# A change to a kernel

A Trainium2 kernel in raw Bass. Each change is traced through the code before it is run; then its result is given, and at the end why.

## The inputs

From the reference program:

~~~python
D_MODEL = 1024
BATCH = 1
SEQ = 512
DEPTH = 2
N_MIXERS = 2
NORM_EPS = 1e-6
GDN_K_HEADS = 8
GDN_V_HEADS = 16
GDN_HEAD_K = 128
GDN_HEAD_V = 128
GDN_CONV = 4
GDN_CHUNK = 64
GDN_QK = GDN_K_HEADS * GDN_HEAD_K
GDN_V = GDN_V_HEADS * GDN_HEAD_V
GDN_CONV_DIM = 2 * GDN_QK + GDN_V
GDN_PROJ = GDN_CONV_DIM + GDN_V + 2 * GDN_V_HEADS
SC_WIDTH = 2 * D_MODEL
SC_CONV = 3
SC_PROJ = 4 * SC_WIDTH
N_GDN_LAYERS = (DEPTH + 1) // 2
N_SC_LAYERS = DEPTH // 2
DEPTH_2 = 1
NSA_WIDTH = D_MODEL // 2
POOL_WIDTH = D_MODEL // 4
SGU_WIDTH = D_MODEL // 4
MIX_WIDTH = NSA_WIDTH + POOL_WIDTH + SGU_WIDTH
NSA_HEADS = 8
NSA_KV_GROUPS = 2
HEADS_PER_GROUP = NSA_HEADS // NSA_KV_GROUPS
HEAD_DIM = NSA_WIDTH // NSA_HEADS
KV_WIDTH = NSA_KV_GROUPS * HEAD_DIM
GATE_WIDTH = NSA_HEADS * 3
CMP_STRIDE = 16
CMP_LEN = 2 * CMP_STRIDE
CMP_HIDDEN = 2 * HEAD_DIM
SEL_BLOCK = 64
SEL_TOPK = 16
N_LOCAL_SEL = 2
SEL_RATIO = SEL_BLOCK // CMP_STRIDE
SEL_AGG = (1.0, 2.0, 2.0, 2.0, 1.0)
WINDOW = 512
def setup_inputs(seed=0):
    out = dict(first_inputs(seed))
    for name, value in second_inputs(seed + 1).items():
        if name != "x":
            out[name + "_2"] = value
    return out
def setup_inputs(seed=0):
    import zlib
    import numpy as np
    out = dict(_drawn_inputs(seed))
    spreads = {}
    factors = {'rel_bias_2': 3.515,
     'cmp_pos_2': 3.424,
     'cmp_b1_2': 41.045,
     'cmp_b2_2': 24.021,
     'sgu_norm_g_2': 2.728,
     'sgu_norm_b_2': 44.515,
     'conv_b_2': 8.0}
    for name, (base, spread) in spreads.items():
        noise = np.random.default_rng([zlib.crc32(name.encode()), seed]).standard_normal(out[name].shape)
        drawn = base * np.exp(spread * noise) if base else spread * noise
        out[name] = __import__('jax').numpy.asarray(drawn.astype(out[name].dtype))
    for name, factor in factors.items():
        out[name] = (out[name] * factor).astype(out[name].dtype)
    return out
~~~

## The kernel

This version passes the check below. Parts that the changes do not touch are left out, as marked.

~~~python
import itertools
import numpy as np
import concourse.bass as bass
from concourse import mybir
from contextlib import ExitStack
S = 512
D = 1024
P = 128
KD = D // P
NT = S // P
EPS = 1e-6
NEG = -1.0e30
KH, VH = 8, 16
# ... lines 14 to 30 left out
SLOT = 2048
def shape_constants():
    i = np.arange(P)
    row, col = i[:, None], i[None, :]
    parts = [np.eye(P), row <= col, np.where(row <= col, 0.0, NEG)]
# ... lines 36 to 54 left out
class Tally:
    def __init__(self, eng, sem):
        self.eng, self.sem, self.base, self.n = eng, sem, 0, 0
    def did(self, ins):
        ins.then_inc(self.sem, 1)
        self.n += 1
        return self.now()
# ... lines 62 to 67 left out
        self.base, self.n = self.start + i * per, 0
    def leave(self, times):
        assert self.n == self.per, (self.sem, self.n)
        self.base, self.n = self.start + times * self.per, 0
def build(nc, x, pre_norm_w, post_norm_w, gdn_w_in, gdn_conv_w, gdn_A_log, gdn_dt_bias, gdn_norm_w, gdn_w_out,
# ... lines 73 to 80 left out
    with ctx:
# ... lines 82 to 87 left out
        xT = sb("xT", P, KD, S)[:, :].rearrange("p (k s) -> p k s", k=KD)
        ring = sb("ring", P, 2, SLOT)[:, :].rearrange("p (r w) -> p r w", r=2)
        w_hi, w_lo = [sbr(n, 2 * SLOT).rearrange("p (r w) -> p r w", r=2) for n in ("w_hi", "w_lo")]
        h_hi, h_lo = [sbr(n, KD * S).rearrange("p (k s) -> p k s", k=KD) for n in ("h_hi", "h_lo")]
# ... lines 92 to 98 left out
        rs = sb("rs", P, S)
        sq = sb("sq", P, 2, S)[:, :].rearrange("p (r s) -> p r s", r=2)
# ... lines 101 to 104 left out
        ones = masks[:, 10, :]
        ARENA = 24160
        arena = sb("arena", P, ARENA)
        psum = [ctx.enter_context(nc.psum_tensor(f"bank{n}", [P, S], F32)) for n in range(8)]
# ... lines 109 to 123 left out
        PRE = [lambda k: cols[:, 4, k:k + 1], lambda k: cols[:, 4, 8 + k:9 + k],
               lambda k: cols[:, 4, 32 + k:33 + k], lambda k: cols[:, 4, 48 + k:49 + k], lambda k: cols[:, 4, 72 + k:73 + k]]
        POST = [lambda k: cols[:, 4, 16 + k:17 + k], lambda k: cols[:, 4, 24 + k:25 + k],
# ... lines 127 to 136 left out
        h_hi_ready = sem("h_hi_ready")
        ws_ready, ws_hi_ready = sem("ws_ready"), sem("ws_hi_ready")
        chunk_done = sem("chunk_done")
        act_out, dve_out = sem("act_out"), sem("dve_out")
        square_ready = sem("square_ready")
        square_used = sem("square_used")
        rms_ready = sem("rms_ready")
        h_ready = sem("h_ready")
        x_ready = sem("x_ready")
        act_step = sem("act_step")
# ... lines 147 to 211 left out
        y_T, _ = cut(VH * S, KD, S)
# ... lines 213 to 399 left out
        mem_v, at = cut(at, MT, D)
        mem_rows, at = cut(at, MT, D)
# ... lines 402 to 404 left out
        mem_junk = mem_T.rearrange("p k m -> p (k m)")[:, 0:D]
# ... lines 406 to 419 left out
        out_rows_sb, _ = cut(0, NT, D)
# ... lines 421 to 426 left out
        last_rows, _ = cut(NT * D, NT, D)
        row_sums, row_factors = small[:, 20:24], small[:, 24:28]
        x_bank = lambda n: psum[(0, 2)[n % 2]][:, :]
        y_bank = lambda n: psum[(1, 3, 6)[n % 3]][:, :]
# ... lines 431 to 436 stand in the diff
            (0, 0, gdn_conv_w[0].rearrange("t (c p) -> (t c) p", p=P), 128),
            (1, 0, sc_conv_w[0].rearrange("t (c p) -> (t c) p", p=P), 48),
# ... lines 439 to 446 left out
        for n, w in enumerate((mix_norm_pre_2, mix_norm_post_2, mem_norm_pre_2, mem_norm_kv_2, mem_norm_post_2,
# ... lines 448 to 458 left out
        def _(sp):
            st = {"n": 0}
            def slot_free(n):
                if n < 2:
                    return
                last = plan[n - 2]
                if last["kind"] == "split":
                    sp.wait_ge(split_ready, last["splits"])
                elif last["kind"] == "raw":
                    sp.wait_ge(chunk_done, last["read"])
                else:
                    sp.wait_ge(hid_done, 1 + (last["kind"] == "cmp1"))
# ... lines 471 to 480 left out
            wide = lambda n: (lambda r: r[:, 0:n * KD].rearrange("p (k c) -> p k c", k=KD))
# ... lines 482 to 614 left out
        def _(pe):
# ... lines 616 to 652 left out
            def chunk3(slot, c, at=None, release=False, tiles=range(KD), tile_wait=None):
                b = take_bank(at)
                product3(psum[b][:, :], lambda k: w_hi[:, slot, k * 256 + c:k * 256 + c + P],
                         lambda k: w_lo[:, slot, k * 256 + c:k * 256 + c + P],
                         lambda k: h_hi[:, k, :], lambda k: h_lo[:, k, :], release, tiles, tile_wait).then_inc(chunk_done, 1)
            def spare_chunk(slot, c, b, sums=False):
                product3(psum[b][:, :], lambda k: w_hi[:, slot, k * 256 + c:k * 256 + c + P],
                         lambda k: w_lo[:, slot, k * 256 + c:k * 256 + c + P],
                         lambda k: h_hi[:, k, :], lambda k: h_lo[:, k, :],
                         tile_wait=lambda k: norm_sum() if sums and k == KD // 2 else None).then_inc(chunk_done, 1)
                st["chunk"] += 1
            def rows3(t, w, n, c=0, b=None):
# ... lines 665 to 668 left out
                tok_t = slice(t * P, (t + 1) * P)
                product3(psum[b][:, 0:n], lambda k: h_hi[:, k, tok_t], lambda k: h_lo[:, k, tok_t],
                         lambda k: w[0](k)[:, c:c + n], lambda k: w[1](k)[:, c:c + n]).then_inc(chunk_done, 1)
            def norm_sum():
# ... lines 673 to 695 stand in the diff
                        later = [take_bank(None) for _ in range(2)]
                        slab1 = next_slab()
                        half_tile(slab1, later, 0)
                        continue
                    half_tile(slab1, later, k + (k > 4))
                    pe.wait_ge(h_ready, parts + k + 1)
                    low_products(slab, first, k)
                    if k == 4:
                        half_tile(slab1, later, 5)
                for n in range(KD + 1, 2 * KD):
                    half_tile(slab1, later, n)
                    if summed and n == 2 * KD - 2:
                        norm_sum()
            def half_tile(slab, banks, n):
                k, side = n // 2, n % 2
                b, w = banks[side], slice(k * 256 + P * side, k * 256 + P * side + P)
                pe.matmul(psum[b][:, :], w_hi[:, slab, w], h_hi[:, k, :], start=(k == 0), stop=False)
                pe.matmul(psum[b][:, :], w_hi[:, slab, w], h_lo[:, k, :], start=False, stop=False)
# ... lines 714 to 724 stand in the diff
                    mm = pe.matmul(psum[b][:, :], w_hi[:, slab, w], h_lo[:, k, :], start=False, stop=(k == KD - 1))
                    if k == KD - 1:
                        mm.then_inc(chunk_done, 1)
            def out_tile(tiles, a, pair, k, sides=(0, 1)):
                kt, last = min(KD, tiles - KD * a), (tiles - 1) // KD
                if k == 0 and sides[0] == 0:
                    st["slab"] = next_slab()
# ... lines 732 to 738 left out
                for side in sides:
                    o, w = psum[2 * pair + side][:, :], slice(k * 256 + P * side, k * 256 + P * side + P)
                    pe.matmul(o, w_hi[:, st["slab"], w], h_hi[:, k, :], start=(a == 0 and k == 0), stop=False)
                    pe.matmul(o, w_hi[:, st["slab"], w], h_lo[:, k, :], start=False, stop=False)
                    mm = pe.matmul(o, w_lo[:, st["slab"], w], h_hi[:, k, :], start=False, stop=(a == last and k == kt - 1))
                    if k == kt - 1:
                        mm.then_inc(chunk_done, 1)
                if pair == 3 and a < last and k < kt - 1:
# ... lines 747 to 749 left out
            def wide_out(tiles, summed=True):
                passes = (tiles + KD - 1) // KD
                for a in range(passes):
                    for pair in range(4):
                        for sides in ((0,), (1,)) if (a, pair) == (passes - 1, 3) else ((0, 1),):
# ... lines 755 to 761 stand in the diff
            pe.wait_ge(ident_in, 32)
            pe.transpose(psum[0][:, S - P:S - P + 16], par_rows[0:16, 4, :], ident[0:16, 0:16]).then_inc(turned, 1)
            pe.wait_ge(turned_used, 1)
# ... lines 765 to 772 left out
            def first_pair():
                slab = plan[0]["pair"]
                st["n"] += 1
                banks = [take_bank(None) for _ in range(2)]
                part = lambda w, n, k: w[:, slab, k * 256 + P * n:k * 256 + P * n + P]
                def high(n, k):
                    pe.matmul(psum[banks[n]][:, :], part(w_hi, n, k), h_hi[:, k, :], start=(k == 0), stop=False)
                    pe.matmul(psum[banks[n]][:, :], part(w_hi, n, k), h_lo[:, k, :], start=False, stop=False)
                pe.wait_ge(w_hi_ready, plan[0]["splits"])
                for k in range(KD):
                    pe.wait_ge(h_ready, k + 1)
# ... lines 784 to 789 left out
                for n in range(2):
                    for k in range(KD):
                        mm = pe.matmul(psum[banks[n]][:, :], part(w_lo, n, k), h_hi[:, k, :], start=False, stop=(k == KD - 1))
# ... lines 793 to 797 left out
            def token_logits():
                pe.wait_ge(ws_ready, 1)
                product3(psum[4][0:32, :], lambda k: ws_hi[:, k, :], lambda k: ws_lo[:, k, :],
                         lambda k: h_hi[:, k, :], lambda k: h_lo[:, k, :]).then_inc(ba_done, 1)
# ... lines 802 to 1014 left out
            def x_tiles_back(parts):
                for j, k in enumerate(parts):
# ... lines 1017 to 1026 left out
            for pair in range(4):
# ... lines 1028 to 1031 left out
                    x_tiles_back((4 * pair - 8, 4 * pair - 7))
                for sides in ((0,), (1,)) if pair == 3 else ((0, 1),):
                    for k in range(KD):
# ... lines 1035 to 1042 stand in the diff
                if n < 7:
                    spare_chunk(sc_slab, P * (n % 2), n, sums=(n == 4))
                else:
                    chunk3(sc_slab, P)
            sc_out_count = taken(plan[SC0 - 1]["end"])[1] - 1
            def sc_chunks(i, last=False):
                for n in range(8):
                    if n % 2 == 0:
                        pe.wait_ge(split_ready, plan[SC0]["splits"] + 4 * i + 4 + n // 2)
                    chunk3(n // 2 % 2, P * (n % 2), at=(sc_out_count + 8 * i + n + 5, n % 4), release=last and n == 7)
            for i in passes(pe, SC // 256 - 2):
                sc_chunks(i)
            sc_chunks(SC // 256 - 2, last=True)
# ... lines 1056 to 1058 left out
            slab = lambda pos, c: (lambda k: ring[:, pos, k * 256 + c:k * 256 + c + P])
            wide3 = lambda pos: [lambda k, w=w: w[:, pos, k * 256:k * 256 + 256] for w in (w_hi, w_lo)]
# ... lines 1061 to 1072 left out
            def pool_product(c):
                for f in range(2):
                    r = slice(64 * f, 64 * f + 64)
# ... lines 1076 to 1078 left out
            pe.wait_ge(*taken(plan[MIX0 - 1]["end"] - 1))
            for qi in range(NT):
                for h in range(ATT_H):
# ... lines 1082 to 1094 stand in the diff
            for t in range(1, NT):
                rows3(t, wide3(pos), 256, b=row_banks[t])
            pe.wait_ge(*taken(row_chunks))
# ... lines 1098 to 1107 left out
            product3(psum[b][0:24, :], lambda k: ws_hi[:, k, 0:24], lambda k: ws_lo[:, k, 0:24],
                     lambda k: h_hi[:, k, :], lambda k: h_lo[:, k, :]).then_inc(chunk_done, 1)
# ... lines 1110 to 1144 left out
            def value_rows(t):
                if t >= 2:
                    pe.wait_ge(act_out, v_rows_out + t - 2)
# ... lines 1148 to 1192 left out
            def pair_values(s, u):
# ... lines 1194 to 1197 left out
                if pair == 0:
                    pe.wait_ge(act_out, v_rows_out + NT - 1)
# ... lines 1200 to 1269 left out
            pe.wait_ge(h_ready, 32)
# ... lines 1271 to 1309 left out
                        chunk(lambda t: mem_v[:, t, HD * h + P * c:HD * h + P * c + P], MT, lambda t: mem_probT[:, 2 * (h % 2) + t, :], S)
            mem_slab = next_slab()
            chunk3(mem_slab, 0, tile_wait=lambda k: pe.wait_ge(*taken(head_chunk[k])))
# ... lines 1313 to 1321 stand in the diff
                    pe.wait_ge(split_ready, plan[FF1 + 2 + v]["splits"] + 2 * jj)
                    for s in range(2):
                        chunk3(v, P * s, at=(up_out_count + 4 * jj + 2 * v + s + 1, (FF0 + 2 * v + s) % 4), release=last and v + s == 2)
# ... lines 1325 to 1331 left out
            for jj in passes(pe, FK // 2 - 3):
                up_chunks(jj + 1)
            up_chunks(FK // 2 - 2, last=True)
# ... lines 1335 to 1341 stand in the diff
                for j in range(4):
                    mm = pe.transpose(x_bank(n)[:, j * P:(j + 1) * P], xT[:, 4 * (n // NT) + j, n % NT * P:(n % NT + 1) * P], ident)
                mm.then_inc(x_back_done, 1)
# ... lines 1345 to 1355 left out
            pe.wait_ge(square_used, base + KD - 1)
            for t in range(NT):
                pe.matmul(psum[5][:, t:t + 1], rs[:, t * P:(t + 1) * P], ones[:, 0:1], start=True, stop=True)
            pe.wait_ge(square_ready, base + KD)
            for t in range(NT):
                mm = pe.matmul(psum[4][:, t:t + 1], sq[:, (KD - 1) % 2, t * P:(t + 1) * P], ones[:, 0:1], start=True, stop=True)
# ... lines 1362 to 1366 left out
        def _(act):
            own = Tally(act, act_step)
            st = {"chunk": 0, "layer": 0, "used": 0}
            def logs_and_exps():
                act.preload_act_table_set("natural_log_exp_and_others")
            def split_hi(n, arrived=None, used=None, split=None):
# ... lines 1373 to 1379 left out
                act.activation(w_hi[:, plan[n]["pair"], :], ring[:, n % 2, :], ACT.Copy).then_inc(w_hi_ready, 1)
            def split_hi_half(n):
                act.wait_ge(slot_in[n % 2], plan[n]["arrived"])
                act.wait_ge(chunk_done, plan[n - 2]["end"] - 1)
                act.activation(side_of(w_hi[:, plan[n]["pair"], :], 0), side_of(ring[:, n % 2, :], 0), ACT.Copy).then_inc(w_hi_ready, 1)
            def inverse_rms(bank, out_, scale, done, tmp=None):
                own.did(act.activation(out_, bank, ACT.Ln, bias=eps, scale=scale))
# ... lines 1387 to 1396 stand in the diff
                    bank = psum[k if wide else n % 4][:, :]
                    if k % 2 == 0:
                        ahead(k // 2)
                    if k == KD - 2 and early is not None:
                        split_hi(early)
# ... lines 1402 to 1413 stand in the diff
                act.activation(h_hi[:, k, :], source, ACT.Copy).then_inc(out_hi, 1)
            def next_tiles(first, a, tiles, source, ready):
                for k in range(min(KD, tiles - KD * a)):
# ... lines 1417 to 1419 left out
                    else:
                        act.wait_ge(chunk_done, plan[first + 4 * a - 1]["end"])
                    out_high(k, source[:, KD * a + k, :], ready, KD * a + k + 1)
            def first_tiles(first, tiles, source, ready):
                for k in tiles:
                    if k < KD - 1:
                        st["used"] += 1
                        act.wait_ge(tile_used, st["used"])
                    else:
# ... lines 1429 to 1437 stand in the diff
                act.wait_ge(sum_done, st["layer"])
                inverse_rms(psum[7][:, :], rs[:, :], 1.0 / D, rms_ready)
            for m, row, src, n in sorted(par[:9], key=lambda p: p[0] != 4):
# ... lines 1441 to 1443 left out
            for t in range(NT):
                if t < NT - 1:
                    act.wait_ge(x_in[t], 16)
                    act.activation(x_scaled_rows[:, t, :], x_rows[:, t, :], ACT.Square, accum_out=ssq[:, 0, t:t + 1]).then_inc(x_summed, 1)
                act.wait_ge(x_summed, t + 1)
                own.did(act.activation(ssq[:, 1, t:t + 1], ssq[:, 0, t:t + 1], ACT.Ln, bias=eps, scale=1.0 / D))
                own.settle()
                act.activation(ssq[:, 1, t:t + 1], ssq[:, 1, t:t + 1], ACT.Exp, scale=-0.5).then_inc(x_rstd, 1)
            split_hi(0)
            act.wait_ge(turned_used, 1)
            for k in range(KD):
                act.wait_ge(x_turned, k + 1)
                act.activation(h_hi[:, k, :], psum[k][:, :], ACT.Copy, scale=PRE[0](k)).then_inc(h_hi_ready, 1)
# ... lines 1457 to 1460 left out
            for m, n in enumerate((128, 54, 88, 88, 88)):
# ... lines 1462 to 1494 left out
            def projected(g, n):
                c = st["chunk"]
                act.wait_ge(chunk_done, c + 1)
                if n < 8:
                    dst, channel_tile = conv_of(g, n)
                    act.activation(dst, psum[c % 4][:, :], ACT.Copy, scale=GCONV(TAPS - 1, channel_tile)).then_inc(act_out, 1)
                else:
                    if g == 0 and n == 8:
                        act.wait_ge(table_stored, 32)
                    act.activation(z_of(g, n - 8), psum[c % 4][:, :], ACT.Silu).then_inc(act_out, 1)
# ... lines 1505 to 1507 left out
            def table_copy(n):
                act.wait_ge(table_done, n + 1)
                act.activation(table[0:ATT_H, n // 2, 512 * (n % 2):512 * (n % 2) + 512], psum[6 + n % 2][0:ATT_H, :], ACT.Copy,
                               scale=(1.0, -1.0)[n // 2]).then_inc(table_out, 1)
# ... lines 1512 to 1538 left out
            def out_roots(g):
# ... lines 1540 to 1542 left out
                act.activation(ssq[:, 1, :], ssq[:, 1, :], ACT.Exp, scale=-0.5).then_inc(l2_rms, 1)
# ... lines 1544 to 1550 left out
            def query_sums(g, j):
                act.wait_ge(q_turned, 2 * g + j + 1)
                for t in range(NT):
                    rows = psum[2 + j][:, t * P:(t + 1) * P]
                    act.activation(rows, rows, ACT.Square, accum_out=square_sums(g)[:, 4 * j + t:4 * j + t + 1]).then_inc(q_summed, 1)
# ... lines 1556 to 1559 left out
            for g in range(GROUPS):
# ... lines 1561 to 1575 left out
                act.activation(roots, logs, ACT.Exp, scale=0.5).then_inc(key_logs, 1)
# ... lines 1577 to 1607 left out
                parts = (lambda v: v, lambda v: v.rearrange("p (t b c) -> p t b c", t=NT, b=2)[:, :, :, 0:32],
                         lambda v: v.rearrange("p (t c) -> p t c", t=NT)[:, :, 0:64])
                for lv in range(DEEP):
# ... lines 1611 to 1619 left out
                    for h in range(HG):
# ... lines 1621 to 1624 left out
                        act.activation(parts[lv](level_P(h))[lower_rows], parts[lv](psum[4 + h][:, :])[lower_rows], ACT.Copy,
                                       scale=-1.0).then_inc(p_ready, 1)
# ... lines 1627 to 1661 left out
            def x_tiles_back(c):
                for k in {3: range(4), 5: range(4, KD)}.get(c, ()):
                    act.wait_ge(x_back_done, k + 1)
                    act.activation(xT[:, k, :], psum[2 * (k // 4) + k % 2][:, :], ACT.Copy).then_inc(x_back, 1)
# ... lines 1666 to 1709 left out
            def out_of_bank(dst, func=ACT.Copy, scale=1.0, bank=None):
                c = st["chunk"]
                act.wait_ge(chunk_done, c + 1)
                act.activation(dst, psum[c % 4 if bank is None else bank][0:dst.shape[0], 0:dst.shape[1]], func, scale=scale).then_inc(act_out, 1)
# ... lines 1714 to 1751 left out
            act.activation(gate_T[0:24, :], gate_T[0:24, :], ACT.Exp, scale=-1.0).then_inc(gate_scaled, 1)
# ... lines 1753 to 1756 left out
            act.activation(small[:, 5:9], small[:, 5:9], ACT.Exp, scale=-0.5).then_inc(rstd_ready, 1)
# ... lines 1758 to 1769 left out
            def value_rows(t):
                act.wait_ge(chunk_done, st["chunk"] + 1)
                act.activation(att_v[:, t, :], psum[6 + t % 2][:, 0:256], ACT.Copy, scale=rs_col(t)).then_inc(act_out, 1)
# ... lines 1773 to 1778 left out
            def raise_head(s, p, f):
# ... lines 1780 to 1782 left out
                act.activation(e, e, ACT.Exp, bias=neg_max(m, f), scale=-1.0, accum_out=pair_sums(m)[:, f:f + 1]).then_inc(prob_ready, 1)
# ... lines 1784 to 1818 left out
            act.activation(small[:, 1:3], small[:, 1:3], ACT.Exp, scale=-0.5).then_inc(mem_rstd, 1)
            def mem_beside(k):
                if 3 <= k < 7:
                    for j in (2 * k - 6, 2 * k - 5):
                        act.wait_ge(mem_turned, j + 1)
                        act.activation(mem_T[:, j, :], psum[4 + j % 2][:, 0:MEM], ACT.Copy, scale=KVW(j)).then_inc(mem_turned_out, 1)
            def mem_keys(c):
                n = plan[MEM0 - 1]["end"] + c
                act.wait_ge(chunk_done, n + 1)
                act.activation(mem_k[:, c, :], psum[n % 4][:, 0:MEM], ACT.Copy).then_inc(act_out, 1)
            post_norm(2, beside=mem_beside, ahead=lambda pair: split_hi(XOUT + 2 + pair) if pair < 2 else None)
            def mem_between(k):
                if k in (0, 2, 3, 5, 6):
                    mem_keys((0, 2, 3, 5, 6).index(k))
                if k == 4:
                    act.wait_ge(q0_in, 16)
                    act.activation(w_hi[:, Q0["pair"], :], q0_slab, ACT.Copy).then_inc(w_hi_ready, 1)
# ... lines 1836 to 1843 left out
            def mem_values_out(n):
                c = value_chunk[n]
                act.wait_ge(chunk_done, c + 1)
                act.activation(mem_v[:, n % 2, n // 2 * 256:n // 2 * 256 + 256], psum[c % 4][:, 0:256], ACT.Copy).then_inc(act_out, 1)
# ... lines 1848 to 1850 left out
            for n in range(len(mem_units) + 4):
# ... lines 1852 to 1867 left out
                if n in head_out_at:
                    for k in (2 * head_out_at[n], 2 * head_out_at[n] + 1):
                        act.wait_ge(chunk_done, head_chunk[k] + 1)
                        act.activation(h_hi[:, k, :], psum[head_chunk[k] % 4][:, :], ACT.Copy).then_inc(out_hi, 1)
# ... lines 1872 to 1906 left out
            for k in range(KD):
# ... lines 1908 to 1911 left out
                if k < KD - 1:
                    act.activation(ff_y[:, k, :], psum[k][:, :], ACT.Copy, scale=POST[4](k)).then_inc(act_out, 1)
# ... lines 1914 to 1918 left out
            own.did(act.activation(row_factors, row_sums, ACT.Ln, bias=eps, scale=1.0 / D))
            own.settle()
            act.activation(row_factors, row_factors, ACT.Exp, scale=-0.5).then_inc(rms_ready, 1)
# ... lines 1922 to 1924 left out
        def _(dve):
            own = Tally(dve, dve_step)
            st = {"layer": 0, "hi": 0}
            def split_lo(n, count=None):
# ... lines 1929 to 1931 left out
                dve.tensor_tensor(w_lo[:, plan[n]["pair"], :], ring[:, n % 2, :], w_hi[:, plan[n]["pair"], :].bitcast(F32), ALU.subtract)\
                    .then_inc(split_ready, 1)
            def split_lo_halves(n):
                half = lambda v, side: side_of(v[:, plan[n]["pair"], :], side)
                raw = lambda side: side_of(ring[:, n % 2, :], side)
                dve.wait_ge(w_hi_ready, plan[n]["splits"])
                dve.tensor_tensor(half(w_lo, 0), raw(0), half(w_hi, 0).bitcast(F32), ALU.subtract)
                dve.wait_ge(chunk_done, plan[n - 2]["end"])
                own.did(dve.tensor_copy(half(w_hi, 1), raw(1)))
                own.settle()
                dve.wait_ge(split_ready, plan[n]["splits"] - 1)
                dve.tensor_tensor(half(w_lo, 1), raw(1), half(w_hi, 1).bitcast(F32), ALU.subtract).then_inc(split_ready, 1)
            def out_low(k, source, done=out_ready):
                st["hi"] += 1
                dve.wait_ge(out_hi, st["hi"])
                dve.tensor_tensor(h_lo[:, k, :], source, h_hi[:, k, :].bitcast(F32), ALU.subtract).then_inc(done, 1)
            def next_tiles(a, tiles, source):
# ... lines 1949 to 1956 stand in the diff
                    dve.wait_ge(square_ready, base + k + 1)
                    if k == 0:
                        dve.tensor_copy(rs[:, :], sq[:, 0, :]).then_inc(square_used, 1)
                    else:
                        dve.wait_ge(square_used, base + k)
                        dve.tensor_tensor(rs[:, :], rs[:, :], sq[:, k % 2, :], ALU.add).then_inc(square_used, 1)
                    beside(k)
            def post_norm(beside=lambda k: None, between=lambda k: None, ahead=lambda pair: None, second=None, third=None):
                layer = st["layer"]
# ... lines 1966 to 1985 stand in the diff
                    added(k)
                    between(k)
                low_part(KD - 1)
                dve.wait_ge(x_squared, 8 * layer + 8)
                for far in (1, 2, 4):
                    if far == 4 and third is not None:
                        split_lo(third)
                    for k in range(0, KD, 2 * far):
                        ins = dve.tensor_tensor(y_T[:, k, :], y_T[:, k, :], y_T[:, k + far, :], ALU.add)
                        if far < 4:
                            own.did(ins)
                    if far < 4:
                        own.settle()
# ... lines 1999 to 2005 stand in the diff
                    own.did(dve.tensor_scalar(dst, src, w, None, ALU.mult))
                else:
                    own.did(dve.tensor_scalar(dst, src, w, bias, ALU.mult, ALU.add))
                for s in range(1, taps):
                    own.settle()
                    ins = dve.scalar_tensor_tensor(out=dst[:, s:S], in0=src[:, 0:S - s], scalar=weight(taps - 1 - s),
                                                   in1=dst[:, s:S], op0=ALU.mult, op1=ALU.add)
# ... lines 2013 to 2028 left out
            dve.tensor_tensor_reduce(x_scaled_rows[:, NT - 1, :], x_rows[:, NT - 1, :], x_rows[:, NT - 1, :], 1.0, 0.0,
                                     ALU.mult, ALU.add, ssq[:, 0, NT - 1:NT]).then_inc(x_summed, 1)
# ... lines 2031 to 2033 left out
            for k in range(KD):
                dve.wait_ge(h_hi_ready, k + 1)
                dve.scalar_tensor_tensor(out=h_lo[:, k, :], in0=psum[k][:, :], scalar=PRE[0](k), in1=h_hi[:, k, :].bitcast(F32),
                                         op0=ALU.mult, op1=ALU.subtract).then_inc(h_ready, 1)
# ... lines 2038 to 2068 left out
            def token_columns():
# ... lines 2070 to 2076 left out
                dve.tensor_tensor(tmpA, tmpB, ln_beta, ALU.add).then_inc(tok_act, 1)
# ... lines 2078 to 2082 left out
            def convolved(g, n):
                dst, channel_tile = conv_of(g, n)
                src = psum[n % 4]
                dve.wait_ge(act_out, 12 * g + n + 1)
# ... lines 2087 to 2134 left out
            def gated_outs(g):
                dve.wait_ge(act_out, 12 * g + 12)
# ... lines 2137 to 2155 left out
            for g in range(GROUPS):
# ... lines 2157 to 2210 left out
                if ahead:
                    dve.wait_ge(h_ready, 8)
                    convolved(g + 1, 0)
                for c in range(NCH):
# ... lines 2215 to 2234 left out
                    for h in range(HG):
# ... lines 2236 to 2241 left out
                        if c < NCH - 1:
                            dve.scalar_tensor_tensor(out=state[:, h, :], in0=state[:, h, :], scalar=e_end[:, col:col + 1],
                                                     in1=psum[4 + h][:, P:2 * P], op0=ALU.mult, op1=ALU.add).then_inc(state_ready, 1)
                        dve.wait_ge(resid_ready, r0 + h + 1)
                        dve.tensor_tensor(v_T[:, h, i], v_T[:, h, i], psum[4 + h][:, 2 * P:3 * P], ALU.add).then_inc(scan_done, 1)
# ... lines 2247 to 2352 left out
            dve.tensor_reduce(var, sgu_t, AX.X, ALU.add).then_inc(var_ready, 1)
# ... lines 2354 to 2365 left out
            for shift, r0, c0 in ((1, 0, 0), (2, 64, 0), (4, 0, 1), (8, 64, 1)):
                parts = {(0, 0): [(0, P, 0, 2)], (64, 0): [(64, P, 0, 1), (0, P, 1, 2)], (0, 1): [(0, P, 1, 2)],
# ... lines 2368 to 2390 left out
            dve.tensor_tensor(sgu_v, sgu_v, sgu_gb[:, 1:2, :].to_broadcast([P, NT, 256]), ALU.add).then_inc(sgu_norm, 1)
# ... lines 2392 to 2467 left out
            def out_columns(n):
# ... lines 2469 to 2471 left out
                dve.tensor_tensor(h_lo[:, 0:4, i], psum[6 + n % 2][:, :].rearrange("p (c i) -> p c i", c=4),
                                  h_hi[:, 0:4, i].bitcast(F32), ALU.subtract).then_inc(attT_out, 1)
# ... lines 2474 to 2541 left out
            def pair_tiles(jj, last, early=None):
                for v in range(2):
                    for s in range(2):
# ... lines 2545 to 2549 left out
                        if last and (v, s) == (1, 1):
# ... lines 2551 to 2553 left out
                        dve.tensor_tensor(ff_raw[:, 2 * v + s, :], psum[4 + 2 * v + s if early is not None and jj == 1 and 2 * v + s < 3 else (FF0 + 2 * v + s) % 4][:, :], rs[:, :], ALU.mult).then_inc(dve_out, 1)
# ... lines 2555 to 2557 left out
                    if not last and early is None:
# ... lines 2559 to 2576 left out
            next_tiles(1, FK, ff_hid)
            for q in range(5, 9):
                split_lo(FOUT + q)
# ... lines 2580 to 2592 stand in the diff
                dve.scalar_tensor_tensor(out=piece(out_rows_sb, n), in0=y_bank(n), scalar=row_factors[:, n % NT:n % NT + 1],
                                         in1=piece(last_rows, n), op0=ALU.mult, op1=ALU.add).then_inc(final_dve, 1)
        @block.gpsimd
        def _(pool):
            def split_lo(n):
                pool.wait_ge(w_hi_ready, plan[n]["splits"])
                pool.wait_ge(split_ready, plan[n]["splits"] - 1)
                pool.tensor_tensor(w_lo[:, plan[n]["pair"], :], ring[:, n % 2, :], w_hi[:, plan[n]["pair"], :].bitcast(F32), ALU.subtract)\
                    .then_inc(split_ready, 1)
            pool.wait_ge(w_hi_ready, 1)
            pool.tensor_tensor(w_lo[:, plan[0]["pair"], :], ring[:, 0, :], w_hi[:, plan[0]["pair"], :].bitcast(F32), ALU.subtract)\
# ... lines 2604 to 2608 left out
            pool.wait_ge(h_hi_ready, KD)
# ... lines 2610 to 2659 left out
~~~

## The check

Each version is built for the chip and then run in the instruction-level simulator with its race detector on. The run must end, and the outputs must be finite and agree with the reference within bounds. A version can fail by a data race, a semaphore race, a deadlock, NaN or inf, wrong values, a read of memory that it has not written, or a refusal by the build. The simulator fills memory that was never written with NaN and refuses most reads of bytes that still belong to an earlier tile.

## Change 1, to the kernel above

~~~diff
--- before.py
+++ after.py
@@ -431,6 +431,13 @@
         piece = lambda rows, n: rows[:, n % NT, 512 * (n // NT):512 * (n // NT) + 512]
         assert all(plan[FF1 + v]["pair"] == v for v in range(2))
         square_sum = y_T[:, 0, :]
+        HALVED = (0, 1, 3)
+        halves, every = [slice(0, S // 2), slice(S // 2, S)], slice(0, S)
+        halved_before = lambda layer: sum(n < layer for n in HALVED)
+        squares_before = lambda layer: 8 * layer + halved_before(layer)
+        roots_before = lambda layer: 2 * layer + halved_before(layer)
+        units_of = lambda layer: ([(0, half) for half in halves] if layer in HALVED else [(0, every)]) + [(k, every) for k in range(1, KD)]
+        units_before = lambda layer: 8 * layer + halved_before(layer)
         rs_squared = sq[:, 0, :]
         rs_col = lambda t: small[:, 13 + t:14 + t]
         par = [
@@ -673,23 +680,37 @@
                 pe.wait_ge(squares_summed, st["layer"])
                 pe.matmul(psum[7][:, :], ones, square_sum, start=True, stop=True).then_inc(sum_done, 1)
             def out_sum(b=7):
-                base = 8 * st["layer"]
+                base = squares_before(st["layer"])
                 pe.wait_ge(square_used, base + KD - 1)
                 pe.matmul(psum[b][:, :], ones, rs[:, :], start=True, stop=False)
                 pe.wait_ge(square_ready, base + KD)
                 pe.matmul(psum[b][:, :], ones, sq[:, (KD - 1) % 2, :], start=False, stop=True).then_inc(square_used, 1)
                 st["layer"] += 1
+            def half_sums(*totals):
+                base = squares_before(st["layer"])
+                pe.wait_ge(square_used, base + KD - 1)
+                for n, (total, half) in enumerate(zip(totals, halves)):
+                    pe.matmul(psum[total][:, 0:S // 2], ones, rs[:, half], start=True, stop=False)
+                    pe.wait_ge(square_ready, base + KD + n)
+                    pe.matmul(psum[total][:, 0:S // 2], ones, sq[:, (KD - 1) % 2, half], start=False, stop=True).then_inc(square_used, 1)
+                st["layer"] += 1
             def keep_clock(bank, n):
                 for _ in range(n):
                     pe.matmul(R2(psum[bank][:, :]), ident_r, negmask_r.unsqueeze(1).to_broadcast([P, NT, P]), start=True, stop=True)
-            def first_four(parts, idle, summed=False):
+            def first_four(idle, summed=False):
                 pe.wait_ge(*taken(st["chunk"] - 4))
                 keep_clock(4, idle)
                 first = [take_bank(None) for _ in range(2)]
                 slab = next_slab()
+                parts, units = KD + 8 * (st["layer"] - 1), KD + units_before(st["layer"] - 1)
                 for k in range(KD):
-                    pe.wait_ge(h_hi_ready, parts + k + 1)
-                    high_products(slab, first, k)
+                    if k == 0:
+                        for n, half in enumerate(halves):
+                            pe.wait_ge(h_hi_ready, units + n + 1)
+                            high_products(slab, first, k, half)
+                    else:
+                        pe.wait_ge(h_hi_ready, units + k + 2)
+                        high_products(slab, first, k)
                     if k == 0:
                         pe.wait_ge(h_ready, parts + 1)
                         low_products(slab, first, 0)
@@ -714,11 +735,11 @@
                 mm = pe.matmul(psum[b][:, :], w_lo[:, slab, w], h_hi[:, k, :], start=False, stop=(k == KD - 1))
                 if k == KD - 1:
                     mm.then_inc(chunk_done, 1)
-            def high_products(slab, banks, k):
+            def high_products(slab, banks, k, i=every):
                 for side, b in enumerate(banks):
                     w = slice(k * 256 + P * side, k * 256 + P * side + P)
-                    pe.matmul(psum[b][:, :], w_hi[:, slab, w], h_hi[:, k, :], start=(k == 0), stop=False)
-                    pe.matmul(psum[b][:, :], w_lo[:, slab, w], h_hi[:, k, :], start=False, stop=False)
+                    pe.matmul(psum[b][:, i], w_hi[:, slab, w], h_hi[:, k, i], start=(k == 0 and i.start == 0), stop=False)
+                    pe.matmul(psum[b][:, i], w_lo[:, slab, w], h_hi[:, k, i], start=False, stop=False)
             def low_products(slab, banks, k):
                 for side, b in enumerate(banks):
                     w = slice(k * 256 + P * side, k * 256 + P * side + P)
@@ -755,7 +776,7 @@
                             for k in range(min(KD, tiles - KD * a)):
                                 out_tile(tiles, a, pair, k, sides)
                 if summed:
-                    out_sum(5)
+                    half_sums(5, 4)
             pe.wait_ge(eps_set, 3)
             for _ in range(4):
                 pe.matmul(psum[7][:, :], state[:, 0, :], state.rearrange("p h c -> p (h c)"), start=True, stop=True)
@@ -1035,8 +1056,8 @@
                         if pair >= 2 and k == KD // 2 and sides[0] == 0:
                             x_tiles_back((4 * pair - 6, 4 * pair - 5))
                         out_tile(VH, 1, pair, k, sides)
-            out_sum(5)
-            first_four(8, 14)
+            half_sums(5, 6)
+            first_four(6)
             for n in range(4, 8):
                 if n % 2 == 0:
                     sc_slab = next_slab()
@@ -1082,13 +1103,13 @@
                     c0, r = NC * (4 * qi + h % 4), slice(32 * (h // 4), 32 * (h // 4) + NC)
                     mm = pe.transpose(psum[6 + h // 4][:, c0:c0 + NC], prob_T[r, h % 4, qi * P:(qi + 1) * P], ident[r, r])
             mm.then_inc(turn_done, 2)
-            first_four(16, 8, summed=True)
+            first_four(0, summed=True)
             pe.wait_ge(turn_in, 48)
             pe.transpose(psum[4][:, 0:64], pos_rows[0:64, :], ident[0:64, 0:64]).then_inc(turn_done, 1)
             row_banks, row_chunks = (5, 7, None, None), st["chunk"]
             pos = next_slab()
             rows3(0, wide3(pos), 256, b=row_banks[0])
-            pe.wait_ge(rms_ready, 2 * st["layer"])
+            pe.wait_ge(rms_ready, roots_before(st["layer"]))
             for t in range(NT):
                 mm = pe.transpose(psum[6][:, t * P:(t + 1) * P], rs[:, t * P:(t + 1) * P], ident)
             mm.then_inc(rs_turned, 1)
@@ -1313,9 +1334,9 @@
             chunk3(mem_slab, P)
             for n in range(3):
                 pair3()
-            out_sum()
+            half_sums(7, 6)
             assert st["chunk"] == FF0 and st["n"] == FF1
-            first_four(32, 14)
+            first_four(6)
             up_out_count = taken(FF0)[1] - 1
             def up_chunks(jj, last=False):
                 for v in range(2):
@@ -1335,7 +1356,7 @@
             st["chunk"] += 2 * FK - 7
             st["n"] += FK - 2
             wide_out(FK, summed=False)
-            base = 8 * st["layer"]
+            base = squares_before(st["layer"])
             def x_rows_of(n):
                 if n >= 2:
                     pe.wait_ge(x_back, KD + n - 1)
@@ -1387,10 +1408,13 @@
                 own.settle()
                 act.activation(out_, out_, ACT.Exp, scale=-0.5).then_inc(done, 1)
             def square_tile(k, src):
-                n = 8 * st["layer"] + k
+                n = squares_before(st["layer"]) + k
                 if n >= 2:
                     act.wait_ge(square_used, n - 1)
                 act.activation(sq[:, k % 2, :], src, ACT.Square).then_inc(square_ready, 1)
+            def last_copy(layer):
+                act.activation(y_T[:, KD - 1, :], st["last"], ACT.Copy, scale=POST[layer](KD - 1)).then_inc(act_out, 1)
+                st["chunk"] += 1
             def post_norm(layer, early=None, y_T=y_T, beside=lambda k: None, ahead=lambda pair: None, wide=False):
                 for k in range(KD):
                     n = st["chunk"]
@@ -1402,12 +1426,24 @@
                     if k == KD - 1 and early is not None:
                         split_hi_half(early + 1)
                     act.wait_ge(chunk_done, n + 1)
+                    if k == KD - 1 and layer in HALVED:
+                        act.wait_ge(square_used, squares_before(layer) + k - 1)
+                        for half in halves:
+                            act.activation(sq[:, k % 2, half], bank[:, half], ACT.Square).then_inc(square_ready, 1)
+                        st["last"] = bank
+                        if layer == 1:
+                            last_copy(layer)
+                        st["layer"] += 1
+                        for half, total in zip(halves, ((5, 6), (5, 4), None, (7, 6))[layer]):
+                            act.wait_ge(square_used, squares_before(layer) + k + 1 + (half.start > 0))
+                            inverse_rms(psum[total][:, 0:S // 2], rs[:, half], 1.0 / D, rms_ready)
+                        return
                     square_tile(k, bank)
                     act.activation(y_T[:, k, :], bank, ACT.Copy, scale=POST[layer](k)).then_inc(act_out, 1)
                     st["chunk"] += 1
                     beside(k)
                 st["layer"] += 1
-                act.wait_ge(square_used, 8 * st["layer"])
+                act.wait_ge(square_used, squares_before(st["layer"]))
                 inverse_rms(psum[5 if wide else 7][:, :], rs[:, :], 1.0 / D, rms_ready)
             def out_high(k, source, ready, n):
                 act.wait_ge(ready, n)
@@ -1429,9 +1465,13 @@
                         act.wait_ge(chunk_done, plan[first - 1]["end"])
                     out_high(k, source[:, k, :], ready, k + 1)
             def pre_norm(layer, between):
-                for k in range(KD):
-                    act.wait_ge(x_ready, 8 * layer - 8 + k + 1)
-                    act.activation(h_hi[:, k, :], xT[:, k, :], ACT.Copy, scale=PRE[layer](k)).then_inc(h_hi_ready, 1)
+                for u, (k, i) in enumerate(units_of(layer - 1)):
+                    act.wait_ge(x_ready, units_before(layer - 1) + u + 1)
+                    act.activation(h_hi[:, k, i], xT[:, k, i], ACT.Copy, scale=PRE[layer](k)).then_inc(h_hi_ready, 1)
+                    if i == halves[0]:
+                        continue
+                    if i == halves[1] and layer != 2:
+                        last_copy(layer - 1)
                     act.activation(y_T[:, k, :], xT[:, k, :], ACT.Square).then_inc(x_squared, 1)
                     between(k)
             def norm_rms():
@@ -1949,8 +1989,8 @@
                 for k in range(min(KD, tiles - KD * a)):
                     out_low(k, source[:, KD * a + k, :])
             def sum_squares(ahead, beside=lambda k: None):
-                base = 8 * st["layer"]
-                dve.wait_ge(h_ready, base + 8)
+                base = squares_before(st["layer"])
+                dve.wait_ge(h_ready, KD + 8 * st["layer"])
                 for k in range(KD - 1):
                     if k % 2 == 0:
                         ahead(k // 2)
@@ -1966,20 +2006,21 @@
                 sum_squares(ahead, beside)
                 if second is not None:
                     split_lo_halves(second)
-                dve.wait_ge(rms_ready, 2 * layer + 1)
                 if layer == 0:
                     dve.wait_ge(x_back, KD)
-                def scaled(k):
-                    own.did(dve.tensor_tensor(y_T[:, k, :], y_T[:, k, :], rs[:, :], ALU.mult))
-                def added(k):
+                def scaled(k, i=every):
+                    own.did(dve.tensor_tensor(y_T[:, k, i], y_T[:, k, i], rs[:, i], ALU.mult))
+                def added(k, i=every):
                     own.settle()
-                    dve.tensor_tensor(xT[:, k, :], xT[:, k, :], y_T[:, k, :], ALU.add).then_inc(x_ready, 1)
+                    dve.tensor_tensor(xT[:, k, i], xT[:, k, i], y_T[:, k, i], ALU.add).then_inc(x_ready, 1)
                 def low_part(k):
-                    dve.wait_ge(h_hi_ready, 8 * layer + 8 + k + 1)
+                    dve.wait_ge(h_hi_ready, KD + units_before(layer) + len(units_of(layer)) - KD + k + 1)
                     dve.scalar_tensor_tensor(out=h_lo[:, k, :], in0=xT[:, k, :], scalar=PRE[layer + 1](k), in1=h_hi[:, k, :].bitcast(F32),
                                              op0=ALU.mult, op1=ALU.subtract).then_inc(h_ready, 1)
-                scaled(0)
-                added(0)
+                for n, (k, i) in enumerate(units_of(layer)[:-(KD - 1)]):
+                    dve.wait_ge(rms_ready, roots_before(layer) + n + 1)
+                    scaled(k, i)
+                    added(k, i)
                 for k in range(1, KD):
                     scaled(k)
                     low_part(k - 1)
@@ -1999,7 +2040,7 @@
                 ins.then_inc(squares_summed, 1)
                 st["layer"] += 1
             def norm_ready():
-                dve.wait_ge(rms_ready, 2 * st["layer"])
+                dve.wait_ge(rms_ready, roots_before(st["layer"]))
             def conv(dst, src, taps, weight, bias=None):
                 w = weight(taps - 1)
                 if bias is None:
@@ -2580,13 +2621,13 @@
             next_tiles(2, FK, ff_hid)
             split_lo(FOUT + 9)
             sum_squares(lambda pair: split_lo(FOUT + 10 + pair) if pair < 2 else None)
-            dve.wait_ge(square_ready, 8 * st["layer"] + KD)
+            dve.wait_ge(square_ready, squares_before(st["layer"]) + KD)
             dve.tensor_scalar(ff_y[:, KD - 1, :], psum[KD - 1][:, :], POST[4](KD - 1), None, ALU.mult).then_inc(final_dve, 1)
             dve.wait_ge(sum_done, 5)
             own.did(dve.tensor_copy(row_sums, psum[5][:, 0:NT]))
             own.settle()
             dve.tensor_tensor(row_sums, psum[4][:, 0:NT], row_sums, ALU.add).then_inc(squares_summed, 1)
-            dve.wait_ge(rms_ready, 2 * st["layer"] + 1)
+            dve.wait_ge(rms_ready, roots_before(st["layer"]) + 1)
             for n in range(2 * NT):
                 dve.wait_ge(x_back, KD + n + 1)
                 dve.wait_ge(final_done, n + 1)
~~~

### Trace

1. Hunks in order.
- 431: helper names `HALVED=(0,1,3)`, `halves`, `every`, and the counts `squares_before`, `roots_before`, `units_of`, `units_before`.
- 673 (PE): `out_sum` base; new `half_sums`, two matmul pairs into columns 0:256 of two banks; `first_four` computes `parts` and `units`, and handles tile 0 in halves.
- 714: `high_products` takes a column slice.
- 755, 1035, 1313: `half_sums(5, 4)`, `(5, 6)`, `(7, 6)` with new idle counts.
- 1082, 1335: `rms_ready` wait and `base`.
- 1387, 1402 (ACT): `last_copy`; halved branch of `post_norm`.
- 1429 (ACT): `pre_norm` walks units.
- 1949, 1966, 1999, 2580 (DVE): bases, unit waits, halved `scaled`/`added`.

2. Counts. `halved_before` gives 0,1,2,2,3 for layers 0..4. `squares_before` = 0,9,18,26,35; `units_before` is the same; `roots_before` = 0,3,6,8,11.
`square_ready` in a halved layer: k=0..6 give 7, two halves give 9. Layer 2 gives 8. `square_used`: DVE 7 plus PE 2, or 7 plus 1. These agree.
`rms_ready`: two half roots plus one from `norm_rms` = 3; layer 2 gives 2. `norm_ready` after layer 0 waits 3, and the final wait is 11+1=12. These agree.
`x_ready`: DVE gives 9 or 8 per layer, as `units_before` counts. `h_hi_ready`: 8 at the start, then 9, 9, 8, 9.

3. `half_sums` in layer 0. PE waits `square_used` >= 7, so rs holds squares 0..6. It writes bank 5 from rs[:, 0:256], waits `square_ready` >= 8 (first half of tile 7), adds sq[:, 1, 0:256] and raises `square_used` to 8. For n=1 it writes bank 6 from rs[:, 256:512], waits 9, adds, and raises to 9.
ACT waits `squares_before + 7 + 1` = 8, then 9, and takes banks 5 and 6, matching the call. Layers 1 and 3 give (5,4) and (7,6), which also match. Columns 0:256 are written and read in both banks.

4. Does the root's in-place write of rs meet the PE's read? ACT writes rs[:, 0:256] after `square_used` 8; PE then reads only rs[:, 256:512]. The first-half read precedes the incrementing matmul, and the Trainium skill's TensorE page states that matmuls complete in program order. The halves are disjoint bytes, and the second write waits for 9.

5. Are the total banks free? In layer 0 bank 6 still holds tile k=6. `square_used` 7 proves only that its Square is done; the Copy to y_T follows it on ACT. However, the first write to bank 6 comes after the `square_ready` 8 wait, whose increment is on tile 7's first-half Square, behind that Copy. The skill's TensorE page calls ACT strict FIFO, so the Copy has finished.
Bank 5's tile-5 copy precedes the Square of tile 6, which `square_used` 7 covers. In layer 1 the second bank is 4, consumed earlier still. In layer 3 post_norm's tiles sit in `psum[n % 4]`, so 7 and 6 hold no tile. Earlier memory-attention users of bank 6 are largely in lines left out, but `tile_wait=lambda k: pe.wait_ge(*taken(head_chunk[k]))` puts this point after every head's output was copied.
ACT reads bank 5 while PE writes bank 6: different banks, no collision.

6. sq reuse. The halved tile writes sq[:, 1, half] after `square_used` >= base+6, which is DVE's consumption of k=5 in the same slot. In the next layer k=1 has n=base'+1 and waits base', covering both PE reads. k=0 waits base'-1, and the last square in slot 0, k=6, was read at base+7. Closed for the squares.

7. `last_copy`. In layers 0 and 3 the copy of tile 7 into y_T is postponed into `pre_norm`, after h_hi of (0, second half). Could DVE's `scaled(7)` read y_T[:, 7, :] before it? DVE executes `low_part(5)` before reaching k=7. Already `low_part(1)`, run in the trip k=2, waits 8+0+9-8+1+1 = 11 in layer 0: 8 initial plus unit 2, tile 1's h_hi, which is behind `last_copy` in ACT's queue. The read is ordered.
In layer 1 the copy runs at once in `post_norm`, and `layer != 2` skips a second one. `pre_norm(3)` sees only `(0, every)`, so no half compares equal. `pre_norm(4)` copies layer 3.

8. Is the delayed source bank overwritten? Layer 0: bank 7. PE meanwhile writes bank 4 (`keep_clock`, after `taken(chunk-4)`, the copy of k=4) and banks 0..3; `norm_sum` on bank 7 needs `squares_summed`, after all of DVE's tiles. Layer 3: bank n%4 is reused by `later[1]`, four chunks on, and the chunk-reuse waits through `take_bank` lie in a line left out; its known rule of `taken` by chunk covers the last copy's `act_out`.
Layer 1: the transposes into banks 6 and 7 precede `first_four` and wait `taken(plan[MIX0 - 1]["end"] - 1)`, the last copy, now immediate. The totals there sit in 5 and 4, away from 6 and 7, and `first_four(0)` does not run its clock matmuls on bank 4.

9. Does the delay close a cycle? Layer 0: PE may wait for `last_copy`; `last_copy` waits `x_ready` 2, from DVE's two halves, which wait `rms_ready` 1 and 2, which need `half_sums`, already issued by PE. DVE `low_part(0)` waits h_hi count 8+2=10, before `last_copy`. ACT's unit 2 waits `x_ready` 3, which DVE gives after `low_part(0)`. No cycle.

10. `first_four`. After layer 0 PE's layer is 1: parts=8, units=8; half waits 9 and 10, then k=1 waits 11 and k=7 waits 17. Layer 1: parts=16, units=17. Layer 3: parts=32, units=34, equal to 8+9+9+8. All agree.
`high_products` for the first half has start on columns 0:256; the second half has start=False. The skill's PSUM page says `first_mm` clears the bits of the whole 2 KiB bank over the written quadrants, and a later matmul overwrites where the bit is clear. So columns 256:512 are first overwritten by w_hi*h_hi and then accumulate w_lo*h_hi. Nothing sets those bits between, because only columns 0:256 are written there. The two sides use different banks. `low_products` follows over the full width.

11. DVE units. `units_of(layer)[:-(KD - 1)]` is two units in halved layers, one in layer 2. Each waits its own root: `roots_before + n + 1`. It scales y_T[:, 0, half] with rs[:, half] while ACT may be writing the other half of rs: disjoint. `own.settle()` stands before each add. Tiles 1..7 use all of rs, after both roots. `x_back` is still awaited in layer 0 before any add.
In `pre_norm` Square overwrites y_T[:, 0, :] only after the second unit's `x_ready`, when both halves were consumed. x_squared stays at 8 per layer.

12. DVE's rs rewrite: `h_ready >= KD + 8*layer` equals the old base+8, and h_ready still rises by 8 per layer, so `pe.wait_ge(h_ready, 32)` keeps its meaning. The final stage: base 35; `square_ready` 43 is tile 7 of layer 4, given by n=35+k.

13. The early return skips `beside(7)` in halved layers. The printed candidates, `mem_beside` (layer 2, k 3..6) and `x_tiles_back` (keys 3 and 5), do nothing at 7. The calls for layers 0, 1 and 3 are left out, as are possible raw waits on x_ready or rms_ready; nothing printed shows a stale one.

14. Weighing: no fault was found in the printed lines. The riskiest access is DVE's read of y_T[:, 7, :] against the postponed `last_copy`; `low_part`'s wait on h_hi_ready, shifted by `len(units_of(layer)) - KD`, closes it. The remaining doubt is in omitted callers. The forecast is that the version passes.

Verdict before the run: it passes the check (chance of passing: 80 in 100).

### Result

The version passed the check. It also gave the right result on a Trainium2 chip.

## Why change 1 passed

A near version failed with a data race:

~~~text
PsumBankConflict: PSUM bank conflict (core 0): Activation READ(bank6) and the earlier PE WRITE(bank6) both use PSUM bank 6, partitions 0-31, and nothing orders them: the earlier instruction is PE instruction #5392 and engine Activation is only synchronized with PE instructions through #5380.
Prior Instruction I-5648 :  PE Matmult out=[dt.float32@bank6_set+217:[[512, 128], [1, 31]]] in=[dt.float32@masks_set:[[1408, 31], [1, 31]], dt.float32@arena_set+19675:[[24160, 31], [1, 128]]] start_tensor_calc=True stop_tensor_calc=True is_transpose=True tile_size=(32, 128) tile_position=(0, 0) 
[cut]
~~~

From that version to this one:

~~~diff
--- before.py
+++ after.py
@@ -777,5 +777,5 @@
                                 out_tile(tiles, a, pair, k, sides)
                 if summed:
-                    half_sums(5, 6)
+                    half_sums(5, 4)
             pe.wait_ge(eps_set, 3)
             for _ in range(4):
@@ -1435,5 +1435,5 @@
                             last_copy(layer)
                         st["layer"] += 1
-                        for half, total in zip(halves, (5, 6) if wide else (7, 6)):
+                        for half, total in zip(halves, ((5, 6), (5, 4), None, (7, 6))[layer]):
                             act.wait_ge(square_used, squares_before(layer) + k + 1 + (half.start > 0))
                             inverse_rms(psum[total][:, 0:S // 2], rs[:, half], 1.0 / D, rms_ready)
~~~

The riskiest spot is the second-half total of layer 1. There PE issues `half_sums(5, 4)`, then waits `pe.wait_ge(*taken(plan[MIX0 - 1]["end"] - 1))` and transposes slices of `prob_T` into `psum[6 + h // 4]`, that is banks 6 and 7. In layer 1 ACT runs `last_copy(layer)` before `inverse_rms`. That wait therefore protects bank 7's tile but says nothing about ACT having read the totals.

With `half_sums(5, 6)` the second root read bank 6 while the transposes were already allowed to write it. The message names that pair: an ACT READ of bank6 against a 31-partition PE transpose, instruction #5392, with ACT synchronized with PE only through #5380, likely the last total matmul. The skill's PSUM page gives the rule: two engines may not touch the same bank and quadrant at once.

Bank 4 avoids it. `first_four(0, summed=True)` issues no `keep_clock` matmul there. The next printed write, `pe.transpose(psum[4][:, 0:64]`, follows `norm_sum`, whose `squares_summed` wait comes after DVE consumed both roots. The `(5, 4)` entry in ACT's tuple keeps the reader on that bank. Whether the near version fails on a chip: not run.

The trace in hindsight. The forecast was right. Step 8 decided it: in layer 1 the totals "sit in 5 and 4, away from 6 and 7", where the transposes land, and no clock matmul touches bank 4. It omitted the later `psum[4]` transpose, which the `squares_summed` wait inside `norm_sum` orders. Steps 5, 8 and 13 leaned partly on left-out lines: earlier users of bank 6, `take_bank` with `taken`, and the `post_norm` callers. The pass settles those doubts for the checker, and the right result on the chip agrees.

To carry over. When a PSUM total moves to another bank, list the next writes to that bank on PE and check that the wait before them covers the reader of the total, not only the reader of the preceding tile.
